# A change to a kernel

A Trainium2 kernel in raw Bass for eight cores. Each change is traced through the code before it is run; then its result is given, and at the end why.

## The inputs

From the reference program:

~~~python
D_MODEL = 1024
BATCH = 8
SEQ = 2048
DEPTH = 1
DEC_BATCH = 16
DEC_SEQ = 64
PAST_LEN = 4096
CHUNK = 64
D_MIX = D_MODEL
D_SSM = D_MIX // 2
SSM_GROUP = 16
N_SSM_GROUPS = D_SSM // SSM_GROUP
SSM_STATE = 64
D_ATT = D_MIX - D_SSM
N_HEADS = 4
HEAD_DIM = D_ATT // (2 * N_HEADS)
V_DIM = 2 * HEAD_DIM
D_IN = D_SSM + 3 * D_ATT
N_MEM = 256
N_MEM_HEADS = 4
MEM_HEAD_DIM = D_MODEL // N_MEM_HEADS
D_FF = 2816
Q_BLOCK = 128
EPS = 1e-6
F32 = jnp.float32
def setup_inputs(seed: int = 0) -> dict:
    key = jax.random.key(seed)
    keys = iter(jax.random.split(key, 48))
    def nrm(shape, scale=1.0):
        return scale * jax.random.normal(next(keys), shape, F32)
    def gain(shape):
        return 1.0 + nrm(shape, 0.02)
    G, P, H = N_SSM_GROUPS, SSM_STATE, SSM_GROUP
    n_idx = jnp.arange(P, dtype=F32)
    inp = {}
    inp["x_prompt"] = nrm((BATCH, SEQ, D_MODEL))
    inp["x_sample"] = nrm((DEC_BATCH, DEC_SEQ, D_MODEL))
    inp["cache_attn_k"] = nrm((DEPTH, DEC_BATCH, PAST_LEN, N_HEADS, 2 * HEAD_DIM))
    inp["cache_attn_v"] = nrm((DEPTH, DEC_BATCH, PAST_LEN, N_HEADS, V_DIM))
    inp["state_s5_re"] = nrm((DEPTH, DEC_BATCH, G, P), 0.5)
    inp["state_s5_im"] = nrm((DEPTH, DEC_BATCH, G, P), 0.5)
    inp["cache_mem_k"] = nrm((DEPTH, DEC_BATCH, N_MEM, N_MEM_HEADS, MEM_HEAD_DIM))
    inp["cache_mem_v"] = nrm((DEPTH, DEC_BATCH, N_MEM, N_MEM_HEADS, MEM_HEAD_DIM))
    inp["mem_prompt"] = nrm((BATCH, N_MEM, D_MODEL))
    inp["g_ffn1"] = gain((DEPTH, D_MODEL))
    inp["w_ffn1_gu"] = nrm((DEPTH, D_MODEL, 2 * D_FF), D_MODEL ** -0.5)
    inp["w_ffn1_d"] = nrm((DEPTH, D_FF, D_MODEL), D_FF ** -0.5)
    inp["g_mix"] = gain((DEPTH, D_MODEL))
    inp["w_in"] = nrm((DEPTH, D_MODEL, D_IN), D_MODEL ** -0.5)
    inp["ssm_a_re"] = -0.5 + nrm((DEPTH, G, P), 0.01)
    inp["ssm_a_im"] = math.pi * n_idx + nrm((DEPTH, G, P), 0.01)
    inp["ssm_log_dt"] = jax.random.uniform(next(keys), (DEPTH, G), F32, math.log(1e-3), math.log(1e-1))
    inp["ssm_b_re"] = nrm((DEPTH, G, P, H), (2 * H) ** -0.5)
    inp["ssm_b_im"] = nrm((DEPTH, G, P, H), (2 * H) ** -0.5)
    inp["ssm_c_re"] = nrm((DEPTH, G, H, P), (2 * P) ** -0.5)
    inp["ssm_c_im"] = nrm((DEPTH, G, H, P), (2 * P) ** -0.5)
    inp["ssm_d"] = nrm((DEPTH, D_SSM))
    inp["w_glu"] = nrm((DEPTH, D_SSM, D_SSM), D_SSM ** -0.5)
    inp["b_glu"] = nrm((DEPTH, D_SSM), 0.01)
    inp["lambda_q"] = nrm((DEPTH, 2, HEAD_DIM), 0.1)
    inp["lambda_k"] = nrm((DEPTH, 2, HEAD_DIM), 0.1)
    inp["g_subln"] = gain((DEPTH, V_DIM))
    inp["w_out"] = nrm((DEPTH, D_MIX, D_MODEL), D_MIX ** -0.5)
    inp["g_mem"] = gain((DEPTH, D_MODEL))
    inp["g_cross"] = gain((DEPTH, D_MODEL))
    inp["w_cq"] = nrm((DEPTH, D_MODEL, D_MODEL), D_MODEL ** -0.5)
    inp["w_ck"] = nrm((DEPTH, D_MODEL, D_MODEL), D_MODEL ** -0.5)
    inp["w_cv"] = nrm((DEPTH, D_MODEL, D_MODEL), D_MODEL ** -0.5)
    inp["w_co"] = nrm((DEPTH, D_MODEL, D_MODEL), D_MODEL ** -0.5)
    inp["g_ffn2"] = gain((DEPTH, D_MODEL))
    inp["w_ffn2_gu"] = nrm((DEPTH, D_MODEL, 2 * D_FF), D_MODEL ** -0.5)
    inp["w_ffn2_d"] = nrm((DEPTH, D_FF, D_MODEL), D_FF ** -0.5)
    inp["g_final"] = gain((D_MODEL,))
    return inp
~~~

## The kernel

This version passes the check below. Parts that the changes do not touch are left out, as marked.

~~~python
import math
from contextlib import ExitStack
import numpy as np
import concourse.bass as bass
import concourse.mybir as mybir
from concourse.bass_utils import run_bass_kernel_spmd
F32 = mybir.dt.float32
BF16 = mybir.dt.bfloat16
I32 = mybir.dt.int32
AF = mybir.ActivationFunctionType
ALU = mybir.AluOpType
NCORES = 8
D = 1024
# ... lines 14 to 40 left out
class Sig:
    def __init__(self, name, sem, step, counted):
        self.name, self.sem, self.step = name, sem, step
        self.counted = counted
        self.count = {}
        self.n = 0
        self.past = {}
    def up(self, key):
        assert key not in self.count, (self.name, key)
        self.n += self.step
        self.count[key] = self.n
        return self.step
    def wait_ge(self, e, key):
        v = self.step if self.counted is None else self.counted[key]
        if self.past.get(e.engine, 0) < v:
            e.wait_ge(self.sem, v)
            self.past[e.engine] = v
ENGINE_SIGNALS = [
    "const_pool", "const_dve",
    "x_tr", "x_put_dve", "x_put_act",
# ... lines 61 to 67 stand in the diff
    "a_acc", "a_sacc", "a_d", "a_sd", "a_fold", "a_sod", "a_ssq", "a_rate", "a_y", "a_ytr", "a_yput",
    "c_mtr", "c_mput_dve", "c_mput_act", "c_kmm", "c_kput", "c_tmm", "c_tput", "c_vput",
    "c_ktr", "c_kraw_dve", "c_kraw_act",
    "q_mm", "q_put_dve", "q_put_act", "c_sc", "c_ex", "c_pv", "c_rln", "c_rec", "c_o",
    "y_tr", "y_put_dve",
]
DMA_SIGNALS = [
    "d_gc", "d_x0", "d_x1", "d_x2", "d_wg0", "d_wg1", "d_wu0", "d_wu1", "d_wdA", "d_wdB",
    "d_wi0", "d_wi1", "d_kv0", "d_kv1", "d_kv2", "d_spill", "d_reload0", "d_reload1", "d_reload2", "d_reload3", "d_us", "d_ub", "d_t0", "d_ys0", "d_ys1", "d_ys2", "d_ys3", "d_yb",
    "d_prm", "d_b", "d_crw", "d_sout", "d_wglu",
    "d_pw0", "d_pw1", "d_pw2", "d_pw3", "d_alibi", "d_vk0", "d_vk1", "d_v0", "d_v1", "d_kst", "d_kc", "d_ck0", "d_ck1", "d_cv0", "d_cv1",
    "d_mraw", "d_mw0", "d_mw1", "d_mo0", "d_mo1", "d_ckraw", "d_mv1", "d_mv2",
    "d_cw0", "d_cw1", "d_y0", "d_y1", "d_y2", "d_gF",
]
class Kernel:
    def __init__(self, counted):
        self.counted = counted
        self.nc = bass.Bass("TRN2", target_bir_lowering=False)
        self.es = ExitStack()
# ... lines 87 to 110 left out
        self.G = {}
# ... lines 112 to 135 left out
        self.table = {nm: g.count for nm, g in self.G.items()}
# ... lines 137 to 143 left out
    def at(self, name, word, n, dtype=F32):
        size = 4 if dtype == F32 else 2
        assert word % 4 == 0 and word * 4 + n * size <= 212848, (name, word, n)
        return self.nc.alloc_sbuf_tensor_at(name, [128, n], dtype, offset=SBUF_BASE + 4 * word)
    def place(self):
        at = self.at
# ... lines 150 to 162 left out
        self.wd = [at("wd%d" % i, 39744 + 5632 * i, NHC * 512, BF16) for i in range(2)]
        self.sq = [at("sq%d" % i, 51008 + 256 * i, 512, BF16) for i in range(2)]
        self.rs = at("rs", 51520, 512)
        self.xstg = [at("xstg%d" % i, 40256 + 1024 * i, 1024) for i in range(8)]
        self.sq8 = [[at("sq8_%d_%d" % (b, kc), 448 + kc * T + 1536 + 256 * b, 512, BF16) for kc in range(KC)] for b in range(2)]
        self.xnm = [at("xnm%d" % i, 17856 + 4096 * i, KC * w, BF16) for i, w in enumerate((1024, 1152))]
        self.wu_in = at("wi_u", 35136, 4096, BF16)
        self.sqm = [at("sqm%d" % kc, 39360 + 256 * kc, 512, BF16) for kc in range(16)]
        self.sql = at("sql", 43456, 1024, BF16)
        self.rsm = at("rsm", 51008, 512)
        self.wi = [at("wi%d" % i, 26560 + 2048 * i, 4096, BF16) for i in range(2)]
        self.uD = at("uD", 30656, 4 * T, BF16)
        self.rp = at("s5rp", 52032, 544)
        self.prm = at("s5prm", 52032, 384)
        self.ssm = at("s5small", 52576, 384)
        self.sh0 = at("s5h0", 52960, 64)
        self.sg0 = at("s5g0", 53024, 64)
        self.dcolB = at("s5d", 53088, 32)
        self.bglu = at("bglu", 53200, 8)
# ... lines 182 to 187 stand in the diff
        self.xt2 = at("s5xt2", 44992, 1024)
        self.X = at("s5X", 39360, 8192, BF16)
        self.krow = at("s5krow", 43968, 4096, BF16)
        self.GT = at("s5GT", 448, 8192, BF16)
        self.Out = at("s5Out", 4544, 8704, BF16)
        self.T0 = at("s5T0", 8896, 4096, BF16)
        self.T1 = at("s5T1", 10944, 4096, BF16)
        self.U = at("s5U", 12992, 4 * T, BF16)
        self.et = [at("s5et%d" % i, 37184 + 1024 * i, 1024) for i in range(2)]
        self.E = at("s5E", 46016, 4096)
        self.wpow = at("s5wpow", 50624, 224)
        self.rt = [at("s5rt%d" % i, o, 512) for i, o in enumerate((50624, 51136, 45504, 50112))]
        self.gs = [at("s5gs%d" % i, 51648 + 128 * i, 128) for i in range(2)]
        self.outs = at("s5outs", 51904, 96)
        self.yt = [at("s5yt%d" % i, (17344, 45504)[i], 272) for i in range(2)]
        self.yg = [at("s5yg%d" % i, 46016 + 1088 * i, T, BF16) for i in range(4)]
        self.ost = at("s5ost", 43968, 768)
        self.ygT = at("ygT", 3584, 4 * T, BF16)
# ... lines 206 to 231 left out
        self.t1 = [at("t1_%d" % i, 29640 + 128 * i, 128) for i in range(2)]
# ... lines 233 to 276 left out
    def raw(self, t, p0, npart, off, dims, step=1):
        if isinstance(t, bass.AP):
            row, off, t = t.ap[0][0], t.offset + off, t.tensor
        else:
            row = t.shape[1]
        return bass.AP(tensor=t, offset=p0 * row + off, ap=[[step * row, npart]] + [list(d) for d in dims])
# ... lines 283 to 344 left out
        G = self.G
# ... lines 346 to 348 left out
    def pe_consts(self, e):
        G = self.G
        G["const_dve"].wait_ge(e, "idb")
        G["d_gc"].wait_ge(e, len(NORMS) - 1)
        e.transpose(self.ps[6][:, 0:48], self.grow[0:48, :], self.idf[0:48, 0:48]).then_inc(G["s_tr"].sem, G["s_tr"].up("gains"))
    def dve_gains(self, e):
        G = self.G
        G["s_tr"].wait_ge(e, "gains")
# ... lines 357 to 359 left out
        G = self.G
# ... lines 361 to 363 left out
        G = self.G
# ... lines 365 to 378 left out
    def sp_load_x(self, e, i0, i1):
        G = self.G
        for i in range(i0, i1):
# ... lines 382 to 395 left out
        G = self.G
        g, k = self.x_signal(i)
        g.wait_ge(e, k)
        before = i - 1 if i >= 5 else i - 2 if 2 <= i < 4 else None
# ... lines 400 to 411 left out
        G = self.G
# ... lines 413 to 416 left out
        G = self.G
# ... lines 418 to 421 left out
        G = self.G
# ... lines 423 to 436 left out
        G = self.G
# ... lines 438 to 451 left out
        G = self.G
# ... lines 453 to 470 left out
        G = self.G
# ... lines 472 to 480 left out
        G = self.G
        G["n_mm"].wait_ge(e, (key, 7))
        rs = self.norm_rs(key)
        before = ("m", 1024) if key == ("m", 2048) else self.act_norm_before
# ... lines 485 to 496 left out
        G = self.G
# ... lines 498 to 505 left out
    def dve_norm(self, e, key, norm, src, dst, w):
        G = self.G
# ... lines 508 to 511 left out
        G["n_xn"].count[key] = G["n_xn"].n
    def dve_norm_part(self, e, key, norm, kc, src, dst):
        G = self.G
# ... lines 515 to 534 left out
    def pool_ffn(self, e, f):
        G = self.G
# ... lines 537 to 540 left out
        for si in range(2):
            blk = self.ffn_blocks(si)[-1][0]
            for hp in range(NHC // 2):
# ... lines 544 to 558 left out
                if hp >= 2 and si == 0:
# ... lines 560 to 567 left out
                    g.count[f] = g.n
            if si == 1:
                continue
            if f == 1:
                G["x_tr"].wait_ge(e, (16, 1))
                G["d_kst"].wait_ge(e, 3)
                G["d_alibi"].wait_ge(e, "all")
            e.dma_start(out=self.wd[1][:, :].rearrange("p (h n) -> p h n", n=512),
                        in_=wdv[:, :, 512:1024]).then_inc(G["d_wdB"].sem, G["d_wdB"].up(f))
    def pe_ffn(self, e, f):
        G = self.G
        ring = []
        for si in range(2):
# ... lines 581 to 619 left out
            for n, (half, b, c0, c1, oc) in enumerate(downs):
                w, o = c1 - c0, oc % 4
                pt = self.ps[4 + n % 2]
# ... lines 623 to 628 left out
                for hc in range(NHC):
                    m = e.matmul(pt[:, 0:w], lhsT=wv[:, hc, o * 128:(o + 1) * 128],
# ... lines 631 to 640 left out
        G = self.G
# ... lines 642 to 681 left out
    def dve_ffn(self, e, f):
        G = self.G
# ... lines 684 to 686 left out
        for si in range(2):
            s0, s1 = SBS[si]
            for n, (hc, b, c0, c1) in enumerate(self.ffn_pairs(f, si)):
# ... lines 690 to 692 left out
                if f == 1 and si == 0 and n == 20:
                    G["d_alibi"].wait_ge(e, "all")
# ... lines 695 to 723 left out
                    self.dve_y(e, i)
    def mix_tiles(self, what):
        if what == "u":
            return [(oc, c0, c1) for oc in range(4) for (c0, c1) in TB[:2]] + [(oc, c0, c1) for (c0, c1) in TB[2:] for oc in range(4)]
        return [(oc, c0, c1) for oc in range(4) for (c0, c1) in TB]
    def pool_win(self, e, slot, colblk):
        win = self.W["w_in"].rearrange("(k p) n -> p k n", p=128)
        g = self.G["d_wi%d" % slot]
        e.dma_start(out=self.mix_w(colblk)[:, :].rearrange("p (k n) -> p k n", n=512),
                    in_=win[:, :, colblk * 512:(colblk + 1) * 512]).then_inc(g.sem, g.up(colblk))
    def mix_w(self, colblk):
        return self.wu_in if colblk == 0 else self.wi[colblk % 2]
    def pool_mix(self, e):
        G = self.G
        G["f_up"].wait_ge(e, (1, 1, NHC - 1, 4))
        self.pool_win(e, 0, 0)
        G["f_down"].wait_ge(e, (1, 1, 1, 4, 7))
        self.pool_win(e, 1, 1)
# ... lines 742 to 747 stand in the diff
        G = self.G
        G["d_wi%d" % slot].wait_ge(e, colblk)
        tiles = self.mix_tiles(what)
        wv = self.mix_w(colblk)[:, :].rearrange("p (k n) -> p k n", n=512)
        ring = 4 if what == "u" else 2
        for n, (oc, c0, c1) in enumerate(tiles):
            w = c1 - c0
            G["n_xn"].wait_ge(e, ("m", c0))
            if n >= ring:
                G["m_put_act" if what != "u" or self.u_on_act(n - ring) else "m_put_dve"].wait_ge(
                    e, (what, tiles[n - ring][0], tiles[n - ring][1]))
            for kc in range(KC):
                m = e.matmul(self.mix_bank(what, n)[:, 0:w], lhsT=wv[:, kc, oc * 128:(oc + 1) * 128],
                             rhs=self.xm(kc, c0, c1), start=kc == 0, stop=kc == KC - 1)
            m.then_inc(G["m_mm"].sem, G["m_mm"].up((what, oc, c0)))
            if what == "u" and n in (2, 5, 7):
                n0, n1 = TB[{2: 2, 5: 3, 7: 4}[n]]
                self.pe_norm(e, ("m", n0), n1 - n0)
# ... lines 766 to 779 left out
        G = self.G
# ... lines 781 to 786 left out
    def act_mix_pass(self, e, what, both):
        G = self.G
        for n, (oc, c0, c1) in enumerate(self.mix_tiles(what)):
            if both or self.u_on_act(n):
                G["m_mm"].wait_ge(e, (what, oc, c0))
                if what == "q" and oc == 2 and c0 == 0:
                    G["s_e"].wait_ge(e, "all")
# ... lines 794 to 796 left out
        G = self.G
# ... lines 798 to 811 left out
        G = self.G
# ... lines 813 to 830 left out
        G = self.G
# ... lines 832 to 841 left out
        for qd in range(4):
# ... lines 843 to 854 left out
        G = self.G
        G["d_wi1"].wait_ge(e, 3)
        G["m_put_act"].wait_ge(e, ("q", 3, 2048))
        for n, (ti, which, col0, nt, dk, dv) in enumerate(self.kv_tiles()):
# ... lines 859 to 870 left out
        G = self.G
        G["d_t0"].wait_ge(e, 7)
        for n, (ti, which, col0, nt, dk, dv) in enumerate(self.kv_tiles()):
# ... lines 874 to 881 left out
        G = self.G
        for n, (ti, which, col0, nt, dk, dv) in enumerate(self.kv_tiles()):
# ... lines 884 to 886 left out
    def pool_kv(self, e):
        G = self.G
        for n, (ti, which, col0, nt, dk, dv) in enumerate(self.kv_tiles()):
            if which == 1:
# ... lines 891 to 893 left out
                if ti == 16:
                    G["s_outs"].wait_ge(e, "sample")
# ... lines 896 to 903 left out
        G = self.G
# ... lines 905 to 912 left out
        G = self.G
# ... lines 914 to 918 left out
    SLOTS = ["ar", "ai", "dt", "x", "ph", "rho", "k", "rs", "c", "ki", "sin", "cos", "t1", "t2", "rc", "nr", "den", "cr", "ci",
# ... lines 920 to 924 left out
    def H0(self, part, s):
        return self.sh0[:, 32 * part + 16 * s:32 * part + 16 * s + 16]
    def RP(self, part, power, n=1):
        i = 16 - power
        return self.rp[:, 272 * part + 16 * i:272 * part + 16 * (i + n)]
    def sp_s5_small(self, e):
        G, W = self.G, self.W
# ... lines 932 to 945 left out
        G, W = self.G, self.W
# ... lines 947 to 953 left out
        for ri, src in enumerate((W["ssm_c_re"], W["ssm_c_im"])):
# ... lines 955 to 958 left out
    def sp_s5_u(self, e):
        G = self.G
        G["m_put_act"].wait_ge(e, ("u", 3, 2048))
        G["m_put_dve"].wait_ge(e, ("u", 2, 2048))
        for qd in range(4):
# ... lines 964 to 967 left out
        G["d_alibi"].wait_ge(e, "all")
# ... lines 969 to 976 left out
    def sp_s5_t0(self, e):
        G = self.G
        G["d_t0"].wait_ge(e, "zero")
        G["s_tput_act"].wait_ge(e, ("k", 7))
        G["s_tput_dve"].wait_ge(e, ("k", 6))
# ... lines 982 to 987 left out
        G = self.G
        for qd in range(4):
# ... lines 990 to 995 left out
        for qd in range(4):
# ... lines 997 to 1002 left out
        G = self.G
# ... lines 1004 to 1006 left out
        for ri in range(2):
# ... lines 1008 to 1011 left out
    def pe_s5_params(self, e):
        G = self.G
# ... lines 1014 to 1019 left out
        e.transpose(self.ps[4][:, 0:70], self.prm[0:70, 0:128], self.idf[0:70, 0:70]).then_inc(G["s_tr"].sem, G["s_tr"].up("prm"))
    def act_s5_small(self, e, n):
        G = self.G
        if n == 35:
# ... lines 1024 to 1026 left out
            x.then_inc(G["s_a"].sem, G["s_a"].up("dt"))
        if n == 41:
            self.act_lambda(e)
        if n == 62:
            G["s_v"].wait_ge(e, "phase")
            e.activation(out=self.S("rho"), in_=self.S("x"), func=AF.Exp).then_inc(G["s_a"].sem, G["s_a"].up("rho"))
            e.activation(out=self.S("sin"), in_=self.S("rs"), func=AF.Sin).then_inc(G["s_a"].sem, G["s_a"].up("sin"))
            e.activation(out=self.S("cos"), in_=self.S("rc"), func=AF.Sin).then_inc(G["s_a"].sem, G["s_a"].up("cos"))
    def dve_s5_small(self, e):
        G = self.G
        S, RP, H0 = self.S, self.RP, self.H0
        sv = G["s_v"]
        step = [0]
        def done(ins):
            step[0] += 1
            ins.then_inc(sv.sem, sv.up(step[0]))
            sv.wait_ge(e, step[0])
        def tt(out, a, b, op):
            done(e.tensor_tensor(out=out, in0=a, in1=b, op=op))
        def cmul(o_r, o_i, a_r, a_i, b_r, b_i, t1, t2):
            tt(t1, a_r, b_r, ALU.mult)
            yield
            tt(t2, a_i, b_i, ALU.mult)
            yield
            tt(o_r, t1, t2, ALU.subtract)
# ... lines 1052 to 1054 left out
            tt(t2, a_i, b_r, ALU.mult)
            yield
            tt(o_i, t1, t2, ALU.add)
            yield
        G["s_tr"].wait_ge(e, "prm")
        pt = self.ps[6]
# ... lines 1061 to 1063 left out
        done(e.tensor_copy(out=self.lam[:, 0:2], in_=pr[:, 68:70]))
        e.tensor_copy(out=S("ar"), in_=pr[:, 0:16])
        done(e.tensor_copy(out=S("ai"), in_=pr[:, 16:32]))
        self.dve_lambda(e)
        e.tensor_copy(out=self.sh0[:, 0:32], in_=pt[:, 32:64])
        done(e.tensor_copy(out=self.sh0[:, 32:64], in_=pt[:, 64:96]))
        yield
        G["s_a"].wait_ge(e, "dt")
# ... lines 1072 to 1076 left out
        for what, shift in (("rs", 0.0), ("rc", math.pi / 2.0)):
            r, k, c, ki = S(what), S("k"), S("c"), S("ki").bitcast(I32)
            done(e.tensor_scalar(out=r, in0=S("ph"), scalar1=shift, scalar2=None, op0=ALU.add))
            yield
            done(e.tensor_scalar(out=k, in0=r, scalar1=1.0 / two_pi, scalar2=None, op0=ALU.mult))
            yield
            done(e.tensor_copy(out=ki, in_=k))
            yield
            done(e.tensor_copy(out=k, in_=ki))
            yield
            done(e.scalar_tensor_tensor(out=r, in0=k, scalar=-two_pi, in1=r, op0=ALU.mult, op1=ALU.add))
            yield
            done(e.tensor_scalar(out=c, in0=r, scalar1=math.pi, scalar2=two_pi, op0=ALU.is_gt, op1=ALU.mult))
            yield
            tt(r, r, c, ALU.subtract)
            yield
            done(e.tensor_scalar(out=c, in0=r, scalar1=-math.pi, scalar2=two_pi, op0=ALU.is_lt, op1=ALU.mult))
# ... lines 1094 to 1096 left out
            done(e.tensor_scalar(out=r, in0=r, scalar1=3.141592, scalar2=-3.141592, op0=ALU.min, op1=ALU.max))
            yield
        sv.count["phase"] = sv.n
        G["s_a"].wait_ge(e, "cos")
        t1, t2 = S("t1"), S("t2")
# ... lines 1102 to 1107 left out
        for m in (1, 2, 4, 8):
            for p in range(m + 1, 2 * m + 1):
                yield from cmul(RP(0, p), RP(1, p), RP(0, p - m), RP(1, p - m), RP(0, m), RP(1, m), t1, t2)
        for k in range(4):
# ... lines 1112 to 1116 left out
            tt(t2, wi, wi, ALU.mult)
            yield
            done(e.scalar_tensor_tensor(out=S("wi"), in0=wr, scalar=2.0, in1=wi, op0=ALU.mult, op1=ALU.mult))
            yield
            tt(S("wr"), t1, t2, ALU.subtract)
            yield
        done(e.tensor_scalar(out=S("nr"), in0=RP(0, 1), scalar1=-1.0, scalar2=None, op0=ALU.add))
# ... lines 1124 to 1130 left out
        done(e.reciprocal(out=S("den"), in_=S("den")))
        yield
        for out, a, b, op in (("cr", S("nr"), RP(1, 1), ALU.add), ("ci", RP(1, 1), S("nr"), ALU.subtract)):
            tt(t1, a, S("ar"), ALU.mult)
            yield
            tt(t2, b, S("ai"), ALU.mult)
            yield
            tt(S(out), t1, t2, op)
# ... lines 1139 to 1141 left out
        for s in range(2):
            g0r, g0i = self.sg0[:, 16 * s:16 * s + 16], self.sg0[:, 32 + 16 * s:48 + 16 * s]
            yield from cmul(g0r, g0i, RP(0, 16), RP(1, 16), H0(0, s), H0(1, s), t1, t2)
        sv.count["small"] = sv.n
    def pool_s5_rotations(self, e):
        G = self.G
        sp = G["s_e"]
        step = [0]
        G["s_v"].wait_ge(e, "small")
        def tt(out, a, b, op):
            e.tensor_tensor(out=out, in0=a, in1=b, op=op).then_inc(sp.sem, sp.up(step[0]))
            sp.wait_ge(e, step[0])
            step[0] += 1
# ... lines 1155 to 1163 left out
        t1, t2 = self.et[0], self.et[1]
        for j in range(7):
# ... lines 1166 to 1169 left out
            b = t2[:, 0:16 * m].rearrange("p (r k) -> p r k", k=m)
            tt(a, er, wr, ALU.mult)
            tt(b, ei, wi, ALU.mult)
            tt(grid(m, m), a, b, ALU.subtract)
# ... lines 1174 to 1176 left out
            if j < 6:
                cr, ci = self.wpow[:, 32 * j:32 * j + 16], self.wpow[:, 32 * j + 16:32 * j + 32]
                nr, ni = self.wpow[:, 32 * j + 32:32 * j + 48], self.wpow[:, 32 * j + 48:32 * j + 64]
                u1, u2 = t1[:, 0:16], t2[:, 0:16]
                tt(u1, cr, cr, ALU.mult)
                tt(u2, ci, ci, ALU.mult)
                tt(nr, u1, u2, ALU.subtract)
                tt(u1, cr, ci, ALU.mult)
                tt(ni, u1, u1, ALU.add)
        sp.count["all"] = sp.n
    def pe_s5_c(self, e):
        G = self.G
        G["d_crw"].wait_ge(e, 3)
        for qd in range(4):
# ... lines 1191 to 1193 left out
        t.then_inc(G["s_tr"].sem, G["s_tr"].up("c"))
    def dve_s5_c(self, e):
        G = self.G
        G["s_tr"].wait_ge(e, "c")
        for qd in range(4):
            for ri in range(2):
                for gs in range(2):
                    x = e.tensor_copy(out=self.raw(self.cT, 64 * gs, 64, ri * 256 + qd * 64, [[16, 4], [1, 16]]),
                                      in_=self.raw(self.ps[4 + qd // 2], 64 * gs, 64, (qd % 2 * 2 + ri) * 128 + gs * 16, [[32, 4], [1, 16]]))
        x.then_inc(G["s_c"].sem, G["s_c"].up(0))
    def x_block(self, d, ri):
        return self.X[:, (d * 2 + ri) * 2048:(d * 2 + ri + 1) * 2048]
    def dve_s5_tables(self, e):
        G = self.G
        sx = G["s_x"]
        step = [0]
        def done(ins):
            step[0] += 1
            ins.then_inc(sx.sem, sx.up(step[0]))
            return step[0]
        def tt(out, a, b, op):
            return done(e.tensor_tensor(out=out, in0=a, in1=b, op=op))
        def after(n):
            sx.wait_ge(e, n)
        S = self.S
# ... lines 1219 to 1224 left out
        G["s_v"].wait_ge(e, "small")
# ... lines 1226 to 1228 left out
        after(tt(v3(u2), v3(bi), wide("ci"), ALU.mult))
        after(tt(bb[0], u1, u2, ALU.subtract))
        tt(v3(u1), v3(bi), wide("cr"), ALU.mult)
        after(tt(v3(u2), v3(br), wide("ci"), ALU.mult))
        after(tt(bb[1], u1, u2, ALU.add))
        t1, t2 = self.xt1, self.xt2
        G["m_put_dve"].wait_ge(e, ("u", 2, 2048))
        for d in range(2):
            for half in range(2):
                def b3(ri):
                    return self.raw(self.bb, 0, 128, ri * 256 + half * 128, [[16, 8], [0, 8], [1, 16]])
                def k3(ri):
                    return self.raw(self.rp, 0, 128, ri * 272 + (9 - 8 * d) * 16 + half * 8, [[1, 8], [16, 8], [0, 16]])
                def t3(t):
                    return t[:, 0:1024].rearrange("p (r s h) -> p r s h", h=16, s=8)
                def x3(ri):
                    return self.x_block(d, ri)[:, half * 1024:(half + 1) * 1024].rearrange("p (r s h) -> p r s h", h=16, s=8)
                tt(t3(t1), b3(0), k3(0), ALU.mult)
                after(tt(t3(t2), b3(1), k3(1), ALU.mult))
                after(tt(x3(0), t3(t1), t3(t2), ALU.subtract))
                tt(t3(t1), b3(0), k3(1), ALU.mult)
                after(tt(t3(t2), b3(1), k3(0), ALU.mult))
                after(tt(x3(1), t3(t1), t3(t2), ALU.add))
            sx.count[("x", d)] = sx.n
# ... lines 1253 to 1278 stand in the diff
            if k % 2 == 0:
                self.s5_table_put(e, "g", k, 0)
        for what in ("k", "t"):
# ... lines 1282 to 1287 stand in the diff
        G["n_xn"].wait_ge(e, ("m", 2048))
        for what in ("g", "k", "t"):
            for k in range(8):
                if k % 2 == 1:
                    self.s5_table_put(e, what, k, 1)
    def s5_table_put(self, e, what, k, on_act):
        G = self.G
        G["s_tmm"].wait_ge(e, (what, k))
        pt = self.ps[4 + k % 4]
        g = G["s_tput_act" if on_act else "s_tput_dve"]
        if what == "g":
            qd, d = k // 2, k % 2
            dst = self.raw(self.GT, 0, 128, qd * 2048 + d * 1024, [[1, 1024]])
            src = pt[:, :].bitcast(BF16)
        elif what == "k":
            dst = self.raw(self.krow, 0, 16, k // 2 * 1024 + k % 2 * 128, [[256, 4], [1, 128]])
            src = pt[0:16, :].rearrange("p (j c) -> p j c", j=4)
        else:
            dst = self.raw(self.T1, 0, 128, k // 2 * 1024 + k % 2 * 128, [[256, 4], [1, 128]])
            src = pt[:, :].rearrange("p (j c) -> p j c", j=4)
# ... lines 1308 to 1314 left out
    def out_w(self, pr, gs, ri, i0):
        o = ri * 4352 + pr * 272 + i0 * 16
        return self.raw(self.Out, 64 * gs, 64, o, [[1, 128]])
    def pe_s5_tables(self, e):
        G = self.G
        done = {}
        order = []
        for what in ("g", "k", "t"):
            for k in range(8):
                order.append((what, k))
        G["s_c"].wait_ge(e, 0)
        for i, (what, k) in enumerate(order):
            if i >= 4:
                before = order[i - 4]
                G["s_tput_act" if before[1] % 2 else "s_tput_dve"].wait_ge(e, before)
            pt = self.ps[4 + k % 4]
            if what == "g":
                qd, d = k // 2, k % 2
                G["s_x"].wait_ge(e, ("x", d))
                ptv = pt[:, :].bitcast(BF16)
                for ri in range(2):
                    for p in range(4):
                        o = (ri * 4 + p) * 128
                        src = self.x_block(d, ri)[:, (qd * 4 + p) * 128:(qd * 4 + p + 1) * 128]
                        t = e.transpose(ptv[:, o:o + 128], src, self.idb[:, :])
# ... lines 1340 to 1345 stand in the diff
                    if what == "k":
                        lhs = self.raw(self.X, 64 * gs, 64, ri * 2048 + pr * 128 + 112, [[1, 16]])
                        t = e.matmul(pt[0:16, j * 128:(j + 1) * 128], lhsT=lhs, rhs=self.out_w(pr, gs, ri, 0), start=ri == 0, stop=ri == 1)
                    else:
                        lhs = self.x_block(0, ri)[64 * gs:64 * gs + 64, pr * 128:(pr + 1) * 128]
                        t = e.matmul(pt[:, j * 128:(j + 1) * 128], lhsT=lhs, rhs=self.out_w(pr, gs, ri, 1), start=ri == 0, stop=ri == 1)
            t.then_inc(G["s_tmm"].sem, G["s_tmm"].up((what, k)))
    def u_cols(self, g, j, k0, n):
        o = g * 272 + j * 136 + k0
        return self.U[:, o:o + n]
    def pe_s5_in(self, e, qd):
        G = self.G
        G["d_ub"].wait_ge(e, 7)
        G["s_tput_act"].wait_ge(e, ("t", 7))
        G["s_tput_dve"].wait_ge(e, ("t", 6))
        if qd >= 2:
            G["s_z"].wait_ge(e, ("in", qd - 2))
        for p in range(4):
            for gs in range(2):
                g = (qd * 4 + p) * 2 + gs
                for ri in range(2):
                    pt = self.ps[4 + 2 * (qd % 2) + ri][64 * gs:64 * gs + 64, p * 128:(p + 1) * 128]
                    for d in range(2):
                        m = e.matmul(pt, lhsT=self.gt(qd, d, ri, p)[:, 64 * gs:64 * gs + 64], rhs=self.u_cols(g, 1 - d, 0, 128),
                                     start=d == 0, stop=d == 1)
        m.then_inc(G["s_gmm"].sem, G["s_gmm"].up(qd))
    def pe_s5_in_sample(self, e):
        G = self.G
        G["d_ub"].wait_ge(e, 7)
        G["m_put_act"].wait_ge(e, ("k", 3, 2048))
        for pr in range(16):
            for gs in range(2):
                for ri in range(2):
                    pt = self.ps[0][64 * gs:64 * gs + 64, ri * 128 + pr * 8:ri * 128 + pr * 8 + 8]
                    for d in range(2):
                        m = e.matmul(pt, lhsT=self.gt(pr // 4, d, ri, pr % 4)[:, 64 * gs:64 * gs + 64],
                                     rhs=self.u_cols(2 * pr + gs, 1 - d, 128, 8), start=d == 0, stop=d == 1)
        m.then_inc(G["s_gmm"].sem, G["s_gmm"].up("sample"))
    def hp_cols(self, ri, pr, k0, n, p0=0, npart=128):
        o = (pr // 4) * 2048 + ri * 544 + (pr % 4) * 136 + k0
        return self.raw(self.GT, p0, npart, o, [[1, n]])
    def dve_s5_turn(self, e, key, a, b, er, ei, t1, t2, zr, zi, sign):
        sz = self.G["s_z"]
        o_r, o_i = (ALU.subtract, ALU.add) if sign > 0 else (ALU.add, ALU.subtract)
        e.tensor_tensor(out=t1, in0=a, in1=er, op=ALU.mult).then_inc(sz.sem, sz.up((key, 0)))
        e.tensor_tensor(out=t2, in0=b, in1=ei, op=ALU.mult).then_inc(sz.sem, sz.up((key, 1)))
        sz.wait_ge(e, (key, 1))
        for n, z in enumerate(zr):
            out, c = z
            x = e.tensor_tensor(out=out, in0=c(t1), in1=c(t2), op=o_r)
# ... lines 1396 to 1398 left out
        e.tensor_tensor(out=t2, in0=a, in1=ei, op=ALU.mult).then_inc(sz.sem, sz.up((key, 4)))
        sz.wait_ge(e, (key, 4))
        for n, z in enumerate(zi):
            out, c = z
            x = e.tensor_tensor(out=out, in0=c(t1), in1=c(t2), op=o_i)
        x.then_inc(sz.sem, sz.up((key, 5)))
        sz.wait_ge(e, (key, 5))
    def dve_s5_scan(self, e, qd):
        G = self.G
        sz = G["s_z"]
        if qd == 0:
            G["s_e"].wait_ge(e, "all")
# ... lines 1411 to 1415 left out
        t1, t2, zr, zi = self.rt
        er = self.E[:, qd * 512:qd * 512 + 512]
        ei = self.E[:, 2048 + qd * 512:2048 + qd * 512 + 512]
        G["s_gmm"].wait_ge(e, qd)
        pa, pb = self.ps[4 + 2 * (qd % 2)][:, :], self.ps[5 + 2 * (qd % 2)][:, :]
        self.dve_s5_turn(e, ("turn", qd), pa, pb, er, ei, t1[:, :], t2[:, :], [(zr[:, :], same)], [(zi[:, :], same)], -1)
        sz.count[("in", qd)] = sz.n
        for p in range(4):
            rate = self.raw(self.ssm, 0, 128, self.slot("r16") + qd * 4 + p, [[0, 128]])
            for out, z in ((t1, zr), (t2, zi)):
# ... lines 1426 to 1429 left out
        if qd == 0:
            G["s_gmm"].wait_ge(e, "sample")
        e.tensor_tensor(out=zr[:, :], in0=t1[:, :], in1=er, op=ALU.mult).then_inc(sz.sem, sz.up(("b", qd, 0)))
        e.tensor_tensor(out=zi[:, :], in0=t2[:, :], in1=ei, op=ALU.mult).then_inc(sz.sem, sz.up(("b", qd, 1)))
        sz.wait_ge(e, ("b", qd, 1))
        for ri, op in ((0, ALU.subtract), (1, ALU.add)):
            if ri:
                e.tensor_tensor(out=zr[:, :], in0=t2[:, :], in1=er, op=ALU.mult).then_inc(sz.sem, sz.up(("b", qd, 4)))
# ... lines 1438 to 1446 left out
        sz.count[("hp", qd)] = sz.n
    def dve_s5_scan_sample(self, e):
        G = self.G
        sz = G["s_z"]
        G["s_gmm"].wait_ge(e, "sample")
# ... lines 1452 to 1455 left out
        def ev(part):
            return self.raw(self.E, 0, 128, part * 2048, [[128, 16], [0, 2], [1, 4]])
# ... lines 1458 to 1461 left out
        for ri in range(2):
            first = self.raw(g[ri], 0, 128, 0, [[8, 16], [4, 2]])
            x = e.tensor_tensor(out=first, in0=first, in1=self.raw(self.sg0, 0, 128, 32 * ri, [[1, 16], [16, 2]]), op=ALU.add)
        x.then_inc(sz.sem, sz.up(("s", "first")))
        sz.wait_ge(e, ("s", "first"))
        t1, t2, zr, zi = (t for t in self.rt)
        self.dve_s5_turn(e, ("turn", "s"), v(g[0]), v(g[1]), ev(0), ev(1), v(t1), v(t2), [(v(zr), same)], [(v(zi), same)], -1)
# ... lines 1469 to 1474 left out
        for out, z in ((t1, zr), (t2, zi)):
# ... lines 1476 to 1478 left out
        self.dve_s5_turn(e, ("back", "s"), v(t1), v(t2), ev(0), ev(1), v(zr), v(zi), [(v(g[0]), same)], [(v(g[1]), same)], 1)
    def dve_s5_states(self, e):
        G = self.G
        sz = G["s_z"]
        for ri in range(2):
# ... lines 1484 to 1493 left out
        x.then_inc(G["s_outs"].sem, G["s_outs"].up("sample"))
    def pe_s5_out(self, e):
        G = self.G
        G["s_outs"].wait_ge(e, "sample")
        for ri in range(2):
            for wch in range(3):
                k = ri * 3 + wch
                pt = self.ps[6 + k // 4][0:16, (k % 4) * 128:(k % 4) * 128 + 128]
                t = e.transpose(pt, self.raw(self.outs, 0, 128, ri * 48 + wch, [[3, 16]]), self.idf[:, :])
        t.then_inc(G["s_otr"].sem, G["s_otr"].up(0))
        G["d_t0"].wait_ge(e, 7)
        for g in range(32):
            pr, gs = g // 2, g % 2
            pt = self.ps[g % 4]
# ... lines 1508 to 1513 left out
            e.matmul(pt[:, 0:272], lhsT=t_cols(self.T0), rhs=self.u_cols(g, 0, 0, 272), start=True, stop=False)
            e.matmul(pt[:, 136:272], lhsT=t_cols(self.T1), rhs=self.u_cols(g, 0, 0, 136), start=False, stop=False)
            for j in range(2):
                for ri in range(2):
                    m = e.matmul(pt[:, j * 136:(j + 1) * 136], lhsT=self.out_w(pr, gs, ri, 1 + 8 * j),
# ... lines 1519 to 1521 left out
        G = self.G
# ... lines 1523 to 1529 left out
        G = self.G
# ... lines 1531 to 1541 left out
        G = self.G
# ... lines 1543 to 1546 left out
        G = self.G
# ... lines 1548 to 1559 left out
    def act_s5_glu(self, e):
        G = self.G
        G["s_v"].wait_ge(e, "small")
# ... lines 1563 to 1568 left out
        G = self.G
# ... lines 1570 to 1588 left out
        G = self.G
# ... lines 1590 to 1611 left out
        G = self.G
# ... lines 1613 to 1639 left out
        G = self.G
# ... lines 1641 to 1702 left out
        G = self.G
# ... lines 1704 to 1719 left out
        G = self.G
# ... lines 1721 to 1727 left out
    def dve_alibi(self, e):
        G = self.G
        a = self.stg
        def done(ins, key):
            ins.then_inc(G["a_rows"].sem, G["a_rows"].up(key))
            G["a_rows"].wait_ge(e, key)
# ... lines 1734 to 1739 left out
        done(x, "rows")
# ... lines 1741 to 1744 left out
        done(x, "chunk")
# ... lines 1746 to 1749 left out
        done(e.tensor_scalar(out=self.k_neg[:, :], in0=self.k_rel[:, 0:64], scalar1=-1.0, scalar2=None, op0=ALU.mult), "neg")
        for h in range(4):
            e.memset(self.k_corr[64:128, h * 128:h * 128 + 64], -240000.0)
        done(e.tensor_tensor(out=self.k_dist[:, :], in0=self.k_rel[:, 0:64], in1=self.k_neg[:, :], op=ALU.max), "abs")
        done(e.tensor_tensor(out=self.k_dist[:, :], in0=self.k_ib[:, :], in1=self.k_dist[:, :], op=ALU.subtract), "dist")
# ... lines 1755 to 1757 left out
        done(e.tensor_scalar(out=self.k_gain[0:1, :], in0=self.k_gain[0:1, :], scalar1=1.0 - LAM_INIT, scalar2=None, op0=ALU.mult), "all")
    def pool_alibi_out(self, e):
        G = self.G
        G["a_rows"].wait_ge(e, "all")
# ... lines 1762 to 1774 left out
        e.dma_start(out=self.alz.rearrange("o (k c) -> o k c", c=128), in_=self.raw(self.k_zero, 0, 1, 0, [[0, 16], [1, 128]])
                    ).then_inc(g.sem, g.up("all"))
# ... lines 1777 to 1781 left out
    def sp_variant_rows(self, e, b):
        G = self.G
        G["d_alibi"].wait_ge(e, "all")
# ... lines 1785 to 1791 left out
    def sp_attn_consts(self, e):
        G = self.G
        G["kv_mm"].wait_ge(e, 35)
        G["s_outs"].wait_ge(e, "sample")
# ... lines 1796 to 1804 left out
        G = self.G
# ... lines 1806 to 1825 left out
    def dve_lam(self, e):
        G = self.G
        lt = self.lam
        G["a_lact"].wait_ge(e, 1)
        e.scalar_tensor_tensor(out=lt[:, 5:6], in0=lt[:, 4:5], scalar=-LAM_INIT, in1=lt[:, 3:4], op0=ALU.add, op1=ALU.subtract
# ... lines 1831 to 1833 left out
        e.tensor_copy(out=lt[64:128, 7:8], in_=lt[64:128, 5:6]).then_inc(G["a_c"].sem, G["a_c"].up("all"))
    def pe_lambda(self, e):
        G = self.G
# ... lines 1837 to 1841 left out
        G = self.G
# ... lines 1843 to 1847 left out
        G = self.G
# ... lines 1849 to 1851 left out
        G = self.G
# ... lines 1853 to 1879 left out
        G = self.G
# ... lines 1881 to 1884 left out
        before = []
# ... lines 1886 to 1899 left out
    def pe_seven(self, e, seven, sig, key):
# ... lines 1901 to 1905 left out
        seven.append((sig, key))
    def pe_keys(self, e, c, hh, seven):
        G = self.G
# ... lines 1909 to 1916 left out
    def pe_scores(self, e, n, it):
        G = self.G
        pt = self.ps[n % 4]
        if n >= 4:
            G["a_ex"].wait_ge(e, n - 4)
        if it[0] == "p":
# ... lines 1923 to 1925 left out
            for t in range(self.p_tiles(it)):
                kt = 2 * i + t
                for m in range(2):
                    o = (t * 2 + m) * 128
                    x = e.matmul(pt[:, o:o + 128], lhsT=self.var_k(h, m, kt), rhs=self.var_q(h, m, j * 128, 128), start=True, stop=kt < j)
                    if kt == j:
                        x = e.matmul(pt[:, o:o + 128], lhsT=self.idb[:, :], rhs=self.corr[:, h * 128:(h + 1) * 128], start=False, stop=True)
        elif it[0] == "s":
# ... lines 1934 to 1937 left out
            e.matmul(pt[:, :], lhsT=self.ALs[0:2, :], rhs=self.raw(self.ABs, 0, 2, h * 32 + c * 8 + 4 * half, [[1, 4], [0, 128]]),
                     start=True, stop=False)
            for t in range(4):
                o = hh * 1024 + (4 * half + t) * 128
                x = e.matmul(pt[:, t * 128:(t + 1) * 128], lhsT=self.kTc[ch % 2][:, o:o + 128],
                             rhs=self.qz[:, (s * 4 + h) * 128:(s * 4 + h + 1) * 128], start=False, stop=t == 3)
        else:
            s, hp, hh = it[1:]
            h = 2 * hp + hh
            e.matmul(pt[0:64, 0:128], lhsT=self.fm(self.kT, h, TP + 64 * s, TP + 64 * s + 64), rhs=self.qz[:, (s * 4 + h) * 128:(s * 4 + h + 1) * 128],
                     start=True, stop=False)
            x = e.matmul(pt[0:64, 0:128], lhsT=self.idb[0:64, 0:64], rhs=self.raw(self.DNb, 0, 64, h * 64, [[0, 2], [1, 64]]),
# ... lines 1950 to 1952 left out
        G = self.G
# ... lines 1954 to 1987 left out
        G = self.G
# ... lines 1989 to 1994 left out
        G = self.G
# ... lines 1996 to 2006 left out
        G = self.G
# ... lines 2008 to 2034 left out
        G = self.G
# ... lines 2036 to 2039 left out
        G = self.G
# ... lines 2041 to 2068 left out
        G = self.G
# ... lines 2070 to 2081 left out
        G = self.G
# ... lines 2083 to 2087 left out
    def dve_prompt_end(self, e, task, n):
        G = self.G
# ... lines 2090 to 2093 left out
        od, ssq, rc, t1, pt = self.od[k % 2], self.ssq[k % 2], self.rc[blk % 2], self.t1[blk % 2], self.ps[4 + blk % 2]
# ... lines 2095 to 2098 left out
        e.reciprocal(out=rc[:, 0:2], in_=self.raw(pt, 0, 128, d, [[129, 2]])).then_inc(sd.sem, sd.up((blk, 0)))
        sd.wait_ge(e, (blk, 0))
        e.tensor_scalar(out=rc[:, 2:3], in0=rc[:, 1:2], scalar1=self.lam[:, 5:6], scalar2=None, op0=ALU.mult)
        e.tensor_scalar(out=t1[:, :], in0=pt[:, v:v + 128], scalar1=rc[:, 0:1], scalar2=None, op0=ALU.mult).then_inc(sd.sem, sd.up((blk, 1)))
        sd.wait_ge(e, (blk, 1))
        e.scalar_tensor_tensor(out=o, in0=pt[:, 129 + v:257 + v], scalar=rc[:, 2:3], in1=t1[:, :], op0=ALU.mult, op1=ALU.add
# ... lines 2105 to 2112 left out
        G = self.G
# ... lines 2114 to 2123 left out
        G = self.G
# ... lines 2125 to 2144 left out
        G = self.G
# ... lines 2146 to 2155 left out
        G = self.G
# ... lines 2157 to 2164 left out
        G = self.G
# ... lines 2166 to 2176 left out
        G = self.G
# ... lines 2178 to 2193 left out
        G = self.G
# ... lines 2195 to 2212 left out
        G = self.G
# ... lines 2214 to 2261 left out
        G = self.G
        for tt in range(2):
# ... lines 2264 to 2284 left out
        G = self.G
        for tt in range(2):
# ... lines 2287 to 2314 left out
        G = self.G
# ... lines 2316 to 2323 left out
        G = self.G
# ... lines 2325 to 2384 left out
        G = self.G
# ... lines 2386 to 2426 left out
        G = self.G
# ... lines 2428 to 2458 left out
        G = self.G
# ... lines 2460 to 2467 left out
        G = self.G
# ... lines 2469 to 2484 left out
        G = self.G
# ... lines 2486 to 2498 left out
        G = self.G
# ... lines 2500 to 2574 left out
~~~

## The check

Each version is built for the chip and then run in the instruction-level simulator with its race detector on. The run must end, and the outputs must be finite and agree with the reference within bounds. A version can fail by a data race, a semaphore race, a deadlock, NaN or inf, wrong values, a read of memory that it has not written, or a refusal by the build. The simulator fills memory that was never written with NaN and refuses most reads of bytes that still belong to an earlier tile.

## Change 1, to the kernel above

~~~diff
--- before.py
+++ after.py
@@ -61,7 +61,7 @@
     "n_sq", "n_mm", "n_ln", "n_rs", "n_xn",
     "f_gate", "f_up", "f_silu", "f_mul", "f_down", "f_res",
     "m_mm", "m_put_dve", "m_put_act", "kv_mm", "kv_put", "kv_tok",
-    "s_tr", "s_v", "s_a", "s_e", "s_c", "s_x", "s_tmm", "s_tput_act", "s_tput_dve", "s_gmm", "s_z", "s_outs",
+    "s_tr", "s_v", "s_a", "s_e", "s_po", "s_c", "s_x", "s_tmm", "s_tput_act", "s_tput_dve", "s_gmm", "s_z", "s_outs",
     "s_otr", "s_ost", "s_ymm", "s_yd", "s_gelu", "s_glumm", "s_gate", "s_ygate",
     "p_mm", "p_res",
     "a_stg", "a_rows", "a_ones", "a_c", "a_lam", "a_lmm", "a_lact", "a_qz", "a_ktr", "a_kput", "a_sc", "a_ex", "a_pv",
@@ -182,6 +182,8 @@
         self.dtraw = at("s5dt", 52416, 32)
         self.crw = at("s5crw", 44992, 1024)
         self.cT = at("s5cT", 43456, 512)
+        self.cN = at("s5cN", 17344, 256)
+        self.pt = [at("s5pt%d" % i, 10944 + 512 * i, 512) for i in range(2)]
         self.braw = at("s5braw", 43968, 512)
         self.bb = at("s5bb", 50112, 512)
         self.xt1 = at("s5xt1", 43968, 1024)
@@ -742,6 +744,7 @@
         G["m_mm"].wait_ge(e, ("u", 0, 0))
         self.pool_win(e, 0, 2)
         self.pool_s5_rotations(e)
+        self.pool_s5_out_powers(e)
         G["m_mm"].wait_ge(e, ("q", 3, 2048))
         self.pool_win(e, 1, 3)
     def pe_mix_pass(self, e, what, slot, colblk):
@@ -1253,26 +1256,12 @@
         G["d_spill"].wait_ge(e, (1, 1))
         G["n_xn"].wait_ge(e, ("m", 2048))
         first = [self.raw(self.Out, 0, 128, ri * 4352, [[272, 16], [1, 16]]) for ri in range(2)]
+        done(e.tensor_scalar(out=self.cN[:, :], in0=self.cT[:, 0:256], scalar1=-1.0, scalar2=None, op0=ALU.mult))
         done(e.tensor_copy(out=first[0], in_=v3(self.cT[:, 0:256])))
         done(e.tensor_scalar(out=first[1], in0=v3(self.cT[:, 256:512]), scalar1=-1.0, scalar2=None, op0=ALU.mult))
-        for qd in range(4):
-            for part in range(2):
-                i0, ni = 1 + part * 8, 8
-                def c3(ri):
-                    return self.raw(self.cT, 0, 128, ri * 256 + qd * 64, [[16, 4], [0, ni], [1, 16]])
-                def k3(ri):
-                    return self.raw(self.rp, 0, 128, ri * 272 + (16 - i0) * 16 + qd * 4, [[1, 4], [-16, ni], [0, 16]])
-                def t3(t):
-                    return t[:, 0:64 * ni].rearrange("p (r i h) -> p r i h", i=ni, h=16)
-                def o3(ri):
-                    return self.raw(self.Out, 0, 128, ri * 4352 + qd * 4 * 272 + i0 * 16, [[272, 4], [16, ni], [1, 16]])
-                tt(t3(t1), c3(0), k3(0), ALU.mult)
-                after(tt(t3(t2), c3(1), k3(1), ALU.mult))
-                after(tt(o3(0), t3(t1), t3(t2), ALU.subtract))
-                tt(t3(t1), c3(0), k3(1), ALU.mult)
-                n = tt(t3(t2), c3(1), k3(0), ALU.mult)
-                after(n)
-                after(done(e.scalar_tensor_tensor(out=o3(1), in0=t3(t1), scalar=-1.0, in1=t3(t2), op0=ALU.mult, op1=ALU.subtract)))
+        sx.count["first"] = sx.n
+        for qd in range(2):
+            self.s5_out_powers(e, sx, step, qd, t1, t2)
         sx.count["out"] = sx.n
         G["s_e"].wait_ge(e, "all")
         for k in range(8):
@@ -1282,6 +1271,36 @@
             for k in range(8):
                 if k % 2 == 0:
                     self.s5_table_put(e, what, k, 0)
+    def s5_out_powers(self, e, sig, step, qd, t1, t2):
+        def done(ins):
+            step[0] += 1
+            ins.then_inc(sig.sem, sig.up(step[0]))
+            return step[0]
+        for part in range(2):
+            i0, ni = 1 + part * 8, 8
+            def c3(ri):
+                return self.raw(self.cN if ri == 2 else self.cT, 0, 128, ri % 2 * 256 + qd * 64, [[16, 4], [0, ni], [1, 16]])
+            def k3(ri):
+                return self.raw(self.rp, 0, 128, ri * 272 + (16 - i0) * 16 + qd * 4, [[1, 4], [-16, ni], [0, 16]])
+            def t3(t):
+                return t[:, 0:64 * ni].rearrange("p (r i h) -> p r i h", i=ni, h=16)
+            def o3(ri):
+                return self.raw(self.Out, 0, 128, ri * 4352 + qd * 4 * 272 + i0 * 16, [[272, 4], [16, ni], [1, 16]])
+            done(e.tensor_tensor(out=t3(t1), in0=c3(0), in1=k3(0), op=ALU.mult))
+            sig.wait_ge(e, done(e.tensor_tensor(out=t3(t2), in0=c3(1), in1=k3(1), op=ALU.mult)))
+            sig.wait_ge(e, done(e.tensor_tensor(out=o3(0), in0=t3(t1), in1=t3(t2), op=ALU.subtract)))
+            done(e.scalar_tensor_tensor(out=t3(t1), in0=c3(0), scalar=-1.0, in1=k3(1), op0=ALU.mult, op1=ALU.mult)
+                 if sig.name == "s_x" else e.tensor_tensor(out=t3(t1), in0=c3(2), in1=k3(1), op=ALU.mult))
+            sig.wait_ge(e, done(e.tensor_tensor(out=t3(t2), in0=c3(1), in1=k3(0), op=ALU.mult)))
+            sig.wait_ge(e, done(e.tensor_tensor(out=o3(1), in0=t3(t1), in1=t3(t2), op=ALU.subtract)))
+    def pool_s5_out_powers(self, e):
+        G = self.G
+        G["s_c"].wait_ge(e, 0)
+        G["s_x"].wait_ge(e, "first")
+        step = [0]
+        for qd in range(2, 4):
+            self.s5_out_powers(e, G["s_po"], step, qd, self.pt[0], self.pt[1])
+        G["s_po"].count["all"] = G["s_po"].n
     def act_s5_tables(self, e):
         G = self.G
         G["d_spill"].wait_ge(e, (1, 1))
@@ -1340,6 +1359,7 @@
                 t.then_inc(G["s_tmm"].sem, G["s_tmm"].up((what, k)))
                 continue
             G["s_x"].wait_ge(e, "out")
+            G["s_po"].wait_ge(e, "all")
             for j in range(4):
                 pr, gs = k // 2 * 4 + j, k % 2
                 for ri in range(2):
~~~

### Trace

1. Hunks, in order.
   - `ENGINE_SIGNALS` gains `"s_po"`: one more semaphore.
   - `place` gains `self.cN` (word 17344, 256 fp32) and `self.pt[0..1]` (words 10944 and 11456, 512 fp32 each).
   - `pool_mix` calls `pool_s5_out_powers` between the rotations and the wait on `("q", 3, 2048)`.
   - `dve_s5_tables` writes `cN`, records `sx.count["first"]`, and computes only qd 0 and 1 through a new helper.
   - New `s5_out_powers` and `pool_s5_out_powers`; the latter does qd 2 and 3 on Pool.
   - `pe_s5_tables` waits on `s_po "all"` for "k" and "t".

2. Addresses of the new buffers. `GT` is 448..4544, `Out` 4544..8896, `T0` 8896..10944, `T1` 10944..12992. `U` starts at 12992, and `yt[0]` at 17344 shows that `U` (4*T bf16, 2T words) can end at 17344 with T = 2176. `pt` covers 10944..11968, inside the first half of `T1`. `cN` covers 17344..17600, inside `yt[0]` (17344..17616). `xnm0` starts at 17856, so it is clear of both. No address exceeds an existing one, so the size assertion in `at` is met.

3. Does the table build write `T1` while Pool still uses `pt`? `T1` is written by `s5_table_put` for "t", after `G["s_tmm"].wait_ge(e, (what, k))`. PE increments that only after its matmuls, which now follow `G["s_po"].wait_ge(e, "all")`. That value is the final Pool increment, after the last read of `pt`. DVE and ACT "t" puts are both behind it. Closed by that PE wait.

4. Does `pt` or `cN` overwrite live x? The x rows appear as `448 + kc*T`, so `pt` lies in rows 4 and 5 and `cN` in row 7 (17344 - 15680 = column 1664). DVE passes `G["d_spill"].wait_ge(e, (1, 1))` and `G["n_xn"].wait_ge(e, ("m", 2048))` before writing `cN`. Pool writes `pt` only after `G["s_x"].wait_ge(e, "first")`, set after those two waits. The spill read and the last norm are therefore ordered before Pool too. `sq8` for row 7 also covers `cN`; its use is left out, while the mixer norm has buffers of its own, `sqm` and `sql`. No printed line shows a conflict.

5. Who overwrites `cN` later? `yt[0]` belongs to the y stage, which consumes PE output, and `pe_s5_out` waits on `d_t0` 7. The T0 load waits on `s_tput_act ("k", 7)` and `s_tput_dve ("k", 6)`, which follow PE "k" and hence `s_po "all"`. Pool's reads of `cN` are finished by then.

6. Inputs Pool reads. `cT`: written by DVE, with `s_c` raised on the last copy; VectorE's queue is strict FIFO, and Pool waits on `s_c` as well as the later "first". `cN`: its increment is counted in `sx.n` when "first" is recorded. The three increments must all arrive for that value, so `cN` and both `first` writes have completed. `rp`: Pool waited on `s_v "small"` in the rotations. `cT` (43456..43968) lies between `X` (ending 43456) and `krow` (starting 43968), so the "k" puts do not touch it.

7. Disjoint output writes? For ri, `o3` starts at `ri * 4352 + qd * 4 * 272 + i0 * 16`. DVE qd 0, 1 fill pairs 0..7, elements 16..2175 with gaps at column block 0. Pool starts at 8*272 + 16 = 2192 and ends at 4351. The `first` writes cover block 0 of all sixteen pairs and are completed before Pool starts. No two engines write one element unordered.

8. Count by hand. Each call has 2 parts of 6 instructions. Pool: qd 2 gives keys 1..12, qd 3 gives 13..24, so "all" is 24 steps. Part 0 of qd 2: products 1 and 2, wait 2, subtract 3, wait 3, product 4 over `pt[0]`, product 5 over `pt[1]`, wait 5, subtract 6, wait 6. Waiting for 2 requires both increments, whatever their order. Part 1 reuses `pt` only after wait 6. A middle trip, keys 13 to 18, repeats this; the last is 19 to 24, with wait 24. The GPSIMD warning about unsynchronised cores is met: every dependent instruction has a wait.

   On DVE the list `step` is shared, so `sx` keys continue without a repeat. `sig.wait_ge(e, done(...))` evaluates the instruction before emitting the wait. Trips: 2 qd by 2 parts, 24 increments, then "out". The temporaries `xt1`, `xt2` were last read by an awaited X add.

9. Arithmetic. The old imaginary part was -(c_r*k_i) - c_i*k_r. DVE now forms t1 = (c_r * -1) * k_i and subtracts t2 = c_i * k_r. Pool forms t1 = cN * k_i, where `c3(2)` has offset `2 % 2 * 256 + qd * 64 = qd * 64` in `cN`: 128 for qd 2, and 192 for qd 3, whose last index is 255. The `rp` index for part 0 is (16-1)*16 stepping by -16 to 8*16; for part 1 it is 7*16 down to 0. All in bounds, with the same values. `first[1]` still negates the imaginary part.

10. Are the operands legal? Pool gets only `tensor_tensor` in SBUF, fp32 inputs, with fp32 or bf16 output; no PSUM. On DVE `scalar_tensor_tensor` moves from final subtraction to the product, so its inputs are now `c3(0)` = [16,4],[0,8],[1,16] and `k3(1)` = [1,4],[-16,8],[0,16]. Those cannot be merged into fewer dimensions, whereas the old inputs, contiguous `t3`, could. Does this instruction accept three free dimensions that do not merge? The Trainium skill gives three 3-D patterns for the plain two-tensor layout, but does not state the scalar form's layout. The earlier call presented three free dimensions as written. This remains a risk without a printed line that fails it.

11. Start partitions: all these inputs begin at partition 0, so the Trainium skill's hang between two Vector instructions, which needs two SBUF inputs in different quadrants, does not arise.

12. Is there a wait cycle? Pool at "first" waits on DVE. The DVE prefix needs parameters, the u pass and the m norm; u weights come from `pool_win(0, 0)`, already issued. `pool_win(1, 1)` and `pool_win(0, 2)` for q and k are issued too. The one DMA held back is block 3, for V. PE's kv stage needs it, and the kv block beginning at its `d_t0` wait for 7 comes after the tables. DVE's prefix does not wait on `s_po`. PE "g" needs `s_c` 0, `("x", d)` and its puts. PE waiting for `s_po` stops neither DVE from reaching "first" nor Pool from running. ACT's `s_e "all"` precedes the new Pool work. No printed cycle.

13. The semaphore `s_po` has one incrementer, Pool, and only lower-bound waits, so neither an unordered clear nor a mixed increment appears. `self.pt` could collide with an attribute in left-out lines; none of the printed ones defines it.

14. Weighing. The riskiest new access is Pool's scratch inside `T1`, closed by PE's `s_po "all"` ahead of every "t" matmul. The cross-engine reads of `cT` and `cN` close through "first". The remaining doubt is a build refusal over the broadcast patterns in step 10, followed by unseen users of the reused words. The forecast is a pass.

Verdict before the run: it passes the check (chance of passing: 73 in 100).

### Result

The version was refused by the build.

~~~text
AssertionError: scalar_tensor_tensor: in0 lowers to [[512, 128], [16, 4], [0, 8], [1, 16]], which has 3 free dimensions of more than one element; the compiler back end takes at most two besides the partition dimension (contiguous dimensions merge: slice or rearrange the operand so that they do, or issue one scalar_tensor_tensor per outer index) (the compiler back end: "ScalarTensorTensor instruction requires 2D or 3D inputs")
  line 340, in dve_program: self.dve_mix(e)
  line 844, in dve_mix: self.dve_s5_tables(e)
  line 1264, in dve_s5_tables: self.s5_out_powers(e, sx, step, qd, t1, t2)
  line 1292, in s5_out_powers: done(e.scalar_tensor_tensor(out=t3(t1), in0=c3(0), scalar=-1.0, in1=k3(1), op0=ALU.mult, op1=ALU.mult)
~~~

## Trying a fix

Step 10 raised this: the refused `in0`, [16, 4], [0, 8], [1, 16], is `c3(0)` in the `s_x` arm, three free dimensions against two allowed. VectorE needs the negated product through `tensor_tensor`; `cN`, already written, supplies it and keeps the split. No other printed line repeats the slip.

~~~diff
--- before.py
+++ after.py
@@ -1290,6 +1290,5 @@
             sig.wait_ge(e, done(e.tensor_tensor(out=t3(t2), in0=c3(1), in1=k3(1), op=ALU.mult)))
             sig.wait_ge(e, done(e.tensor_tensor(out=o3(0), in0=t3(t1), in1=t3(t2), op=ALU.subtract)))
-            done(e.scalar_tensor_tensor(out=t3(t1), in0=c3(0), scalar=-1.0, in1=k3(1), op0=ALU.mult, op1=ALU.mult)
-                 if sig.name == "s_x" else e.tensor_tensor(out=t3(t1), in0=c3(2), in1=k3(1), op=ALU.mult))
+            done(e.tensor_tensor(out=t3(t1), in0=c3(2), in1=k3(1), op=ALU.mult))
             sig.wait_ge(e, done(e.tensor_tensor(out=t3(t2), in0=c3(1), in1=k3(0), op=ALU.mult)))
             sig.wait_ge(e, done(e.tensor_tensor(out=o3(1), in0=t3(t1), in1=t3(t2), op=ALU.subtract)))
~~~

The old VectorE loop already built `tensor_tensor` with these broadcast shapes, so the refusal goes. The new VectorE read of `cN` follows a wait on a later `s_x` count, which includes the write of `cN`. Increments stay at six per part, values are unchanged, and no space is added. The remaining risk is a left-out user of the words under `pt` or `cN`, or a wait cycle through Pool's later place; printed waits make both unlikely. Chance of passing: 82 in 100.

The patched version passed the check.

The run confirms that the build accepts the broadcast operands in `tensor_tensor` and that the checks pass; the patched version was not run on a chip. The patch cures the fault for the check and gives up neither the split nor an overlap. "VectorE needs the negated product through `tensor_tensor`" is too strong: the removed final `scalar_tensor_tensor`, over merged temporaries, also supplied the sign and is another place to mend.

## Why change 1 failed

The rule comes from the message: after contiguous dimensions merge, this instruction takes at most two free dimensions of more than one element. The step of 0 in `c3` keeps its neighbours from merging. Before the change, `scalar_tensor_tensor` read `t3(t1)` and `t3(t2)`, which are contiguous and merge to one dimension, and its output `o3(1)` merged to two, because `[16, ni], [1, 16]` is one run.

On a chip. The build refuses this version, so no program exists and nothing reaches a chip.

The trace in hindsight. Step 10 met the deciding line, noted that its inputs cannot merge while the old `t3` inputs could, and asked the right question. It then left the question open as "a risk without a printed line that fails it", and step 14 forecast a pass. The printed code pointed at the danger: the removed block gave broadcast inputs only to `tensor_tensor` and kept `scalar_tensor_tensor` for operands that merge to two dimensions or fewer.

Step 10's remark that the earlier call "presented three free dimensions as written" is true, but it gave the change no support: as lowered, the inputs had one and the output two.

Step 8's count of six increments per part still holds in the patched version, and the matching VectorE wait, on the count of its second product, also puts VectorE's write of `cN` before VectorE reads it.

To carry over. When a change gives `scalar_tensor_tensor` an input whose dimensions may not merge, such as a broadcast or strided view, merge its free dimensions by hand: the build takes at most two of more than one element, whereas in this kernel `tensor_tensor` took three.
